# A change to a kernel

A Trainium2 kernel in raw Bass. Each change is traced through the code before it is run; then its result is given, and at the end why.

## The inputs

From the reference program:

~~~python
D_MODEL = 1024
BATCH = 1
SEQ = 128
DEPTH = 2
DEC_BATCH = 1
DEC_SEQ = 512
PAST_LEN = 128
GRID_W = 64
HEAD_DIM = 64
ROPE_BASE = 10000.0
Q_BLOCK = 128
NORM_EPS = 1e-6
NEG_INF = -1e30
DA_HEADS = 4
DA_QK = 32
DA_V = 2 * DA_QK
NA_HEADS = 4
NA_WIN_R = 8
NA_WIN_C = 16
NA_QCOLS = 16
NA_KCOLS = 2 * NA_WIN_C
SW_HEADS = 4
SW_KV_HEADS = 2
SW_WINDOW = 128
SW_BLOCK = SW_WINDOW
MLA_HEADS = 4
MLA_Q_RANK = 256
MLA_KV_RANK = 128
MLA_NOPE = 64
MLA_ROPE = 32
MLA_V = 64
N_BRANCH = 4
BRANCH_WIDTH = D_MODEL // 4
N_EXPERTS = 16
EC_CAPACITY = 2
D_EXPERT = 1024
IN_SIZES = (
    DA_HEADS * 2 * DA_QK, DA_HEADS * 2 * DA_QK, DA_HEADS * DA_V,
    NA_HEADS * HEAD_DIM, NA_HEADS * HEAD_DIM, NA_HEADS * HEAD_DIM,
    SW_HEADS * HEAD_DIM, SW_KV_HEADS * HEAD_DIM, SW_KV_HEADS * HEAD_DIM,
    MLA_Q_RANK, MLA_KV_RANK, MLA_ROPE,
)
IN_DIM = sum(IN_SIZES)
kernel_name = "hybrid_diffusion_prefix_step"
~~~

The reference program's inputs, by name, type and shape:

~~~text
x_prompt: float32 [1, 128, 1024]
x_sample: float32 [1, 512, 1024]
cache_diff_k: float32 [1, 2, 128, 4, 64]
cache_diff_v: float32 [1, 2, 128, 4, 64]
cache_na_k: float32 [1, 2, 128, 4, 64]
cache_na_v: float32 [1, 2, 128, 4, 64]
cache_swa_k: float32 [1, 2, 128, 2, 64]
cache_swa_v: float32 [1, 2, 128, 2, 64]
cache_mla_ckv: float32 [1, 2, 128, 128]
cache_mla_kpe: float32 [1, 2, 128, 32]
c: float32 [1, 1024]
c_ctx: float32 [1024]
w_mod: float32 [2, 1024, 6144]
b_mod: float32 [2, 6144]
g_norm1: float32 [2, 1024]
g_norm2: float32 [2, 1024]
w_in: float32 [2, 1024, 2464]
da_lambda: float32 [2, 4, 32]
da_subln: float32 [2, 64]
na_rpb: float32 [2, 4, 15, 31]
sw_sink: float32 [2, 4]
mla_q_norm: float32 [2, 256]
mla_w_uq: float32 [2, 256, 384]
mla_kv_norm: float32 [2, 128]
mla_w_ukv: float32 [2, 128, 512]
w_gate: float32 [2, 1024, 4096]
w_branch: float32 [2, 4, 256, 1024]
w_out: float32 [2, 1024, 1024]
w_router: float32 [2, 1024, 16]
w_e_gate: float32 [2, 16, 1024, 1024]
w_e_up: float32 [2, 16, 1024, 1024]
w_e_down: float32 [2, 16, 1024, 1024]
g_final: float32 [1024]
~~~

## The kernel

This version passes the check below. Parts that the changes do not touch are left out, as marked.

~~~python
import math
from contextlib import ExitStack
import numpy as np
import concourse.bass as bass
from concourse import mybir
F32 = mybir.dt.float32
F32R = mybir.dt.float32r
U32 = mybir.dt.uint32
ALU = mybir.AluOpType
ACT = mybir.ActivationFunctionType
AX = mybir.AxisListType
D, L, P = 1024, 2, 128
# ... lines 13 to 15 left out
KD = D // P
GRID_W, HEADS, HD, DQK = 64, 4, 64, 32
NOPE, ROPE_D = 64, 32
DM_ = NOPE + ROPE_D
# ... lines 20 to 29 left out
NW = 512
KC = 2
NQ = KD // KC
RING = 8
HIGH = 4
WIN_N = [512, 512, 512, 512, IN_DIM - 2048]
N_MOD = 6 * D // NW
NG_IN, NG_GATE = 5, 8
CH_MOD = NQ * N_MOD * L
# ... lines 39 to 49 left out
def plan_units():
    units, passes = [], 0
    for bi, (br, b) in enumerate(BLOCKS):
        for hh in range(1 if br == "D" else 2):
            for m in range(T):
                head = b if br == "D" else 2 * b + hh
# ... lines 56 to 61 left out
                n = 2 if br == "A" else 1
                if br == "D":
                    rows = [(0, DM_)]
                elif br == "A":
                    rows = [(64 * hh, 32), (64 * hh + 32, 32)]
                else:
                    rows = [(64 * hh, 64)]
                units.append(dict(bi=bi, br=br, b=b, hh=hh, m=m, head=head, kb=kb, rows=rows,
# ... lines 70 to 77 left out
SCALE = {"A": DQK ** -0.5, "B": HD ** -0.5, "C": HD ** -0.5, "D": DM_ ** -0.5}
# ... lines 79 to 82 left out
A_UNITS = [i for i, u in enumerate(UNITS) if u["br"] == "A"]
B_UNITS = [i for i, u in enumerate(UNITS) if u["br"] == "B"]
N_C = sum(1 for u in UNITS if u["br"] == "C")
C_BEFORE = [sum(1 for u in UNITS[:i] if u["br"] == "C") for i in range(N_UNIT + 1)]
ADDS = [sum(1 for r in range(q) if r // T % 4) for q in range(8 * T + 1)]
A_BEFORE = [sum(1 for a in A_UNITS if a < i) for i in range(N_UNIT + 1)]
TAIL_BEFORE = [sum(1 for u in UNITS[:i] if len(u["kb"]) > 4) for i in range(N_UNIT + 1)]
def segments(u):
# ... lines 91 to 94 left out
    for k0, n in runs:
        a, w = k0 * P, n * P
        while w:
            s = min(w, NW - col % NW)
            out.append((col, a, s))
            col, a, w = col + s, a + s, w - s
    return out
def chunk_no(l, c):
    return CH_MOD + l * CH_LAYER + c
def width_of(g):
    c = (g - CH_MOD) % CH_LAYER
    return WIN_N[-1] if CH_MOD <= g < N_CHUNKS and CH_IN - NQ <= c < CH_IN else NW
# ... lines 107 to 112 stand in the diff
                cache_swa_v, cache_mla_ckv, cache_mla_kpe, c, c_ctx, w_mod, b_mod, g_norm1, g_norm2, w_in,
                da_lambda, da_subln, na_rpb, sw_sink, mla_q_norm, mla_w_uq, mla_kv_norm, mla_w_ukv, w_gate,
                w_branch, w_out, w_router, w_e_gate, w_e_up, w_e_down, g_final,
                k_ident, k_rope, k_mask_na, k_mask_sw,
                y_prompt, y_sample, new_diff_k, new_diff_v, new_na_k, new_na_v, new_swa_k, new_swa_v,
                new_mla_ckv, new_mla_kpe):
    ctx = ExitStack()
    with ctx:
        def sb(name, shape, dt=F32):
            return ctx.enter_context(nc.sbuf_tensor(name, shape, dt))
        def sem(name):
            return ctx.enter_context(nc.semaphore(name))
        x_dram = nc.dram_tensor("x_resid", (T * P, D), F32, kind="Internal").ap()
        xn_dram = nc.dram_tensor("x_normed", (T * P, D), F32, kind="Internal").ap()
        mod_dram = nc.dram_tensor("mod_rows", (L, 2, 6 * D), F32, kind="Internal").ap()
# ... lines 128 to 131 left out
        ring = sb("ring", [P, RING, KC, NW])
        low = over("low", [P, RING, KC, NW], ring_at, 0)
        high = sb("high", [P, HIGH, KC, NW], F32R)
        hT = [sb("hT_high", [P, KD, T * P], F32R), sb("hT_low", [P, KD, T * P], F32R)]
        WORK_N = T * IN_DIM
        work_at = nc.sbuf_base
        work = sb("work", [P, WORK_N])
        ATT_N = 2 * KD * T * P
        att_at = nc.sbuf_base
        att = sb("att", [P, ATT_N])
        u = work[:, :].rearrange("p (m n) -> p m n", m=T)
        merged = work[:, 0:T * D].rearrange("p (m n) -> p m n", m=T)
        mergedT = [over("mergedT_high", [P, KD, T * P], work_at, 5120), over("mergedT_low", [P, KD, T * P], att_at, 0)]
        sig = work[:, 5120:5120 + SIG * NW].rearrange("p (b n) -> p b n", b=SIG)
        gtmp = work[:, 11264:12288].rearrange("p (b n) -> p b n", b=2)
        xt = work[:, 0:T * D].rearrange("p (b n) -> p b n", b=T)
        xn_work = work[:, 5120:7168].rearrange("p (b n) -> p b n", b=2)
        xn_att = att[:, 8192:10240].rearrange("p (b n) -> p b n", b=2)
        sq = work[:, 10240:11264]
        xe = work[:, 0:2048].rearrange("p (b n) -> p b n", b=2)
        xeT = [over("xeT_high", [P, 2, KD, CAP], work_at, 2048), over("xeT_low", [P, 2, KD, CAP], work_at, 3328)]
        hid = work[:, 4608:5632]
        sil = work[:, 5632:6656].rearrange("p (b n) -> p b n", b=2)
        hidT = [over("hidT_high", [P, KD, CAP], work_at, 6656), over("hidT_low", [P, KD, CAP], work_at, 7296)]
        ybuf = work[:, 7936:9984].rearrange("p (b n) -> p b n", b=2)
        affT = work[0:NE, 10240:10240 + T * P]
# ... lines 158 to 167 left out
        oT = [over("oT_high", [P, KD, T * P], att_at, 0), over("oT_low", [P, KD, T * P], att_at, 5120)]
# ... lines 169 to 176 left out
        ident = sb("ident", [P, P])
        w_uq = sb("w_uq", [P, 2, HEADS * DM_])
        w_ukv = sb("w_ukv", [P, 512])
        w_r = sb("w_r", [P, KD, NE])
        w_r2 = [sb("w_r_high", [P, KD, NE], F32R), sb("w_r_low", [P, KD, NE], F32R)]
        qn_b = sb("qn_b", [P, QR])
        kvn_b = sb("kvn_b", [P, KVR])
        lam_b = sb("lam_b", [P, 128])
        sub_b = sb("sub_b", [P, HD])
        sink_b = sb("sink_b", [P, HEADS])
        rtmp = sb("rtmp", [P, 512])
# ... lines 188 to 202 stand in the diff
        s20, v20, r20 = st[:, 50:70], st[:, 70:90], st[:, 90:110]
        mx, negm, sm = st[:, 110:118], st[:, 118:126], st[:, 126:134]
        rinv, cmap, es = st[:, 134:142], st[:, 142:146], st[:, 154:158]
        lam, neglam = st[:, 148:150], st[:, 150:151]
        lg = sb("lg", [P, T, NE])
        lgs = sb("lgs", [P, 2, T])
        top_v = sb("top_v", [NE, CAP])
# ... lines 210 to 216 left out
        ps = [ctx.enter_context(nc.psum_tensor(f"bank{i}", [P, 1024], F32)) for i in range(4)]
        def bank(i, a=0, b=NW):
            return ps[i // 2][:, NW * (i % 2) + a:NW * (i % 2) + b]
        const_in = sem("const_in")
        ring_full = [sem(f"ring_full{i}") for i in range(RING)]
        ring_used = sem("ring_used")
# ... lines 223 to 231 stand in the diff
        var_ready, sd_ready, xn_ready = sem("var_ready"), sem("sd_ready"), sem("xn_ready")
        norm_tr, norm_high, norm_low = sem("norm_tr"), sem("norm_high"), sem("norm_low")
        u_full, u_act, u_dve = sem("u_full"), sem("u_act"), sem("u_dve")
        c_var, c_sd, cn_ready = sem("c_var"), sem("c_sd"), sem("cn_ready")
        kpe_ready = sem("kpe_ready")
        rope_a = sem("rope_a")
# ... lines 238 to 267 left out
        pe_held, pool_held = sem("pe_held"), sem("pool_held")
# ... lines 269 to 272 left out
        BUF = 2
# ... lines 274 to 281 left out
        def w_chunk(w, n0, width, kq):
            return w.rearrange("(k p) n -> p k n", p=P)[:, kq * KC:(kq + 1) * KC, n0:n0 + width]
        def three(out, lhs, rhs_high, rhs_low, start, stop):
            nc.tensor.matmul(out, lhs[0], rhs_high, start=start, stop=False)
            nc.tensor.matmul(out, lhs[0], rhs_low, start=False, stop=False)
            return nc.tensor.matmul(out, lhs[1], rhs_high, start=False, stop=stop)
        def u_counts(l, g):
            return 13 * l + g // 2 + 1, 12 * l + (g + 1) // 2
        def k_src(br, b, kb):
            if br == "A":
# ... lines 292 to 295 left out
        def v_src(un, kb):
            h = un["head"]
            if un["br"] == "D":
# ... lines 299 to 301 left out
            cv, off = {"A": (c_va, AV), "B": (c_vb, BV), "C": (c_vc, CV)}[un["br"]]
            return cv[:, 64 * h:64 * h + 64] if kb == 0 else u[:, kb - 1, off + 64 * h:off + 64 * h + 64]
        def gain_col(l, w, k, m):
            a = ((l * 2 + w) * KD + k) * 2 + (1 if m < TS else 0)
            return amod[:, a:a + 1]
        def shift_col(l, w, k, m):
            a = ((l * 6 + 3 * w) * KD + k) * 2 + (1 if m < TS else 0)
            return modcol[:, a:a + 1]
        block = ctx.enter_context(nc.Block())
        @block.sync
        def _(sp):
            sp.dma_start(ident[:, :], k_ident).then_inc(const_in, 16)
            with nc.allow_non_contiguous_dma("columns of small vectors"):
                sp.dma_start(cT[:, 0, :], c_ctx.rearrange("(k p) -> p k", p=P)).then_inc(const_in, 16)
                sp.dma_start(cT[:, 1, :], c[0].rearrange("(k p) -> p k", p=P)).then_inc(const_in, 16)
                for w, g in ((0, g_norm1), (1, g_norm2)):
                    for l in range(L):
                        sp.dma_start(gn_col[:, 2 * l + w, :], g[l].rearrange("(k p) -> p k", p=P)).then_inc(const_in, 16)
            sp.dma_start(rope[:, :, :], k_rope.rearrange("(m p) n -> p m n", p=P)).then_inc(const_in, 16)
            sp.dma_start(mask_na[:, :], k_mask_na).then_inc(const_in, 16)
            sp.dma_start(mask_sw[:, :, :], k_mask_sw).then_inc(const_in, 16)
            def fill(slot, src, used, width=NW):
# ... lines 324 to 338 stand in the diff
                    sp.wait_ge(lg_full, l)
                    sp.wait_ge(on_ready, T * l)
                row = lambda a: a.rearrange("(a n) -> a n", a=1)
                small = [
                    (qn_b[:, :], row(mla_q_norm[l]).broadcast_to([P, QR])),
                    (kvn_b[:, :], row(mla_kv_norm[l]).broadcast_to([P, KVR])),
                    (lam_b[:, :], da_lambda[l].rearrange("a n -> (a n)").rearrange("(a n) -> a n", a=1).broadcast_to([P, 128])),
                    (sub_b[:, :], row(da_subln[l]).broadcast_to([P, HD])),
                    (sink_b[:, :], row(sw_sink[l]).broadcast_to([P, HEADS])),
# ... lines 348 to 352 left out
                for dst, src in small:
                    sp.dma_start(dst, src).then_inc(small_in, 16)
                if l:
                    sp.wait_ge(xe_tr, 2 * NE * (l - 1) + 2)
# ... lines 357 to 366 left out
                ]:
                    sp.dma_start(dst, src).then_inc(small_in, 16)
                n = 0
                def cache_out():
                    sp.wait_ge(u_act, 13 * (l + 1))
                    sp.wait_ge(u_dve, 12 * (l + 1))
                    sp.wait_ge(cn_ready, T * (l + 1))
                    for dst, src in [(new_mla_ckv[0, l], u[:, T - 1, DCKV:DCKV + KVR]), (new_mla_kpe[0, l], u[:, T - 1, DKPE:DKPE + ROPE_D])] + [
# ... lines 375 to 377 left out
                        sp.dma_start(dst, src).then_inc(kv_out, 16)
                def dense(w, n0, width=NW, chunks=NQ):
                    nonlocal n
                    for kq in range(chunks):
                        if n == CH_IN + RING:
                            cache_out()
                        g = chunk_no(l, n)
                        fill(g % RING, w_chunk(w, n0, width, kq), g - RING + 1, width)
                        n += 1
                for j in range(NG_IN):
                    dense(w_in[l], j * NW, WIN_N[j])
                for j in range(NG_GATE):
                    half, br = j // 4, j % 4
                    dense(w_gate[l], br * D + half * NW)
                    dense(w_branch[l, br], half * NW, chunks=1)
                for j in range(2):
                    dense(w_out[l], j * NW)
                g0 = chunk_no(l, CH_DENSE)
                def matrix(w, n, g, i):
                    for c in range(2 * NQ):
                        half, kq = divmod(c, NQ)
                        src = w[l].rearrange("e (k p) n -> p e k n", p=P)[
                            :, bass.ds(n, 1), kq * KC:(kq + 1) * KC, half * NW:(half + 1) * NW]
                        fill((g + c) % RING, src.rearrange("p e k n -> p (e k) n"), i * (2 * CH_EXP) + (g + c - RING + 1))
# ... lines 402 to 408 left out
                with sp.Fori(0, LOOPED) as i:
# ... lines 410 to 413 left out
            for j in range(HIGH):
                g = N_CHUNKS + j
                fill(g % RING, w_chunk(w_e_down[L - 1, NE - 1], 0, NW, j), g - RING + 1)
        @block.tensor
        def _(pe):
            mm, tr = nc.tensor.matmul, nc.tensor.transpose
            def split_done(g, i=None):
                s, n = (low_pool, LOW_POOL[g]) if by_pool(g) else (low_dve, LOW_DVE[g])
                if i is None:
                    pe.wait_ge(s, n)
                else:
                    pe.wait_ge(s, i * (2 * CH_EXP // 4 * (1 if by_pool(g) else 3)) + n)
            def turn4(dst, src, done):
                for k in range(4):
                    ins = tr(dst(k), src(k), ident[:, :])
# ... lines 429 to 458 stand in the diff
                    t = T * q + m
                    pe.wait_ge(xn_ready, t + 1)
                    if m >= 2:
                        pe.wait_ge(norm_low, 2 * (t - 1))
                    for half in range(2):
                        b = banks + 2 * (m % 2) + half
# ... lines 465 to 469 left out
                def w_in_part(n, m, kq):
                    q, g = T * n + m, chunk_no(l, NQ * n + kq)
                    for k in range(KC):
                        kk = kq * KC + k
                        ins = three(bank(q % 8, 0, WIN_N[n]), [t[:, kk, m * P:(m + 1) * P] for t in hT],
                                    high[:, g % HIGH, k, 0:WIN_N[n]], low[:, g % RING, k, 0:WIN_N[n]], kk == 0, kk == KD - 1)
                    if kq == NQ - 1 and m < T - 1:
                        ins.then_inc(u_full, 1)
                    if m == T - 1:
                        ins.then_inc(ring_used, 1)
# ... lines 480 to 500 left out
                for m in range(T + 1):
# ... lines 502 to 509 left out
                    tr(bank(b, 2 * P, 3 * P), u[:, m, DCKV:DCKV + P] if m < T else c_ckv, ident[:, :])
                    if m < T:
                        for k in range(2):
                            tr(bank(b, k * P, (k + 1) * P), u[:, m, DCQ + k * P:DCQ + (k + 1) * P], ident[:, :])
                    tr(bank(b, 3 * P, 4 * P)[0:DM_, :], u[:, m, DRQ:DRQ + DM_] if m < T else c_kpe, ident[:, :]).then_inc(ct_tr, 1)
# ... lines 515 to 604 left out
                for j in range(NG_GATE):
                    for kq in range(NQ + 1):
                        g = chunk_no(l, CH_IN + (NQ + 1) * j + kq)
                        split_done(g)
                        for m in range(T):
# ... lines 610 to 614 left out
                            for k in range(KC):
                                kk = kq * KC + k
# ... lines 617 to 626 left out
                        ins.then_inc(ring_used, 1)
# ... lines 628 to 635 left out
                def w_out_part(half, m, kq):
                    g = chunk_no(l, CH_DENSE - 2 * NQ + NQ * half + kq)
                    for k in range(KC):
                        kk = kq * KC + k
# ... lines 640 to 643 left out
                    if m == T - 1:
                        ins.then_inc(ring_used, 1)
# ... lines 646 to 677 left out
                tr(bank(3, NE, 2 * NE)[0:CAP, :], top_f[:, :], ident[0:NE, 0:NE]).then_inc(topT_tr, 1)
                def rows_turn(b, fills):
                    pe.wait_ge(xe_in[b], fills)
                    for half in range(2):
                        for k in range(4):
                            kk = 4 * half + k
# ... lines 684 to 688 left out
                def matrix(g, i, first, stat, before=()):
                    for c in range(2 * NQ):
# ... lines 691 to 694 left out
                        for k in range(KC):
                            kk = (c % NQ) * KC + k
                            ins = three(bank(first + c // NQ)[0:CAP, :], stat(kk), high[:, (g + c) % HIGH, k, :],
                                        low[:, (g + c) % RING, k, :], kk == 0, kk == KD - 1)
                        ins.then_inc(ring_used, 1)
                def expert(e, i, last=False):
# ... lines 701 to 704 left out
                    def turn_hid():
                        for half in range(2):
                            pe.wait_ge(hid_ready, n_exp * 2 + (half + 1 + BUF))
                            for k in range(4):
                                kk = 4 * half + k
                                ins = tr(bank(6 + half, k * CAP, (k + 1) * CAP), hid[0:CAP, kk * P:(kk + 1) * P], ident[0:CAP, 0:CAP])
# ... lines 711 to 715 left out
                    rows_of = lambda b: lambda kk: [t[:, b, kk, :] for t in xeT]
# ... lines 717 to 723 left out
                    matrix(g + (2 if last else 4) * NQ, i, 4, lambda kk: [t[:, kk, :] for t in hidT], [(0, hid_in(0)), (2, hid_in(1))])
                pe.wait_ge(xe_ready, 2 * NE * l + 2)
                matrix(g0, 0, 0, lambda kk: [t[:, 0, kk, :] for t in xeT])
                with pe.Fori(0, LOOPED) as i:
# ... lines 728 to 732 left out
        def _(act):
            A = nc.scalar.activation
            def split_high(g, i=None):
                if i is None:
                    act.wait_ge(ring_full[g % RING], 16 * (g // RING + 1))
                    if g >= HIGH:
                        act.wait_ge(ring_used, g - HIGH + 1)
                else:
                    act.wait_ge(ring_full[g % RING], i * (16 * 2 * CH_EXP // RING) + 16 * (g // RING + 1))
                    act.wait_ge(ring_used, i * (2 * CH_EXP) + (g - HIGH + 1))
                w = width_of(g)
                A(high[:, g % HIGH, :, 0:w], ring[:, g % RING, :, 0:w], ACT.Copy).then_inc(high_done, 1)
# ... lines 745 to 770 stand in the diff
                def std(q, m):
                    t = T * q + m
                    act.wait_ge(var_ready, t + 1)
                    A(sd[:, m:m + 1], var[:, m:m + 1], ACT.Sqrt).then_inc(sd_ready, 1)
                def modulate(q, m, banks):
                    t = T * q + m
                    for half in range(2):
                        act.wait_ge(norm_tr, 2 * t + half + 1)
                        b = banks + 2 * (m % 2) + half
                        for k in range(4):
                            kk = 4 * half + k
                            ins = A(bank(b, k * P, (k + 1) * P), bank(b, k * P, (k + 1) * P), ACT.Identity,
                                    bias=shift_col(l, q % 2, kk, m), scale=gain_col(l, q % 2, kk, m))
# ... lines 784 to 791 left out
                for n in range(NG_IN):
                    for kq in range(NQ):
                        g = chunk_no(l, NQ * n + kq)
                        if kq == NQ - 1:
                            for m in range(T):
                                q = T * n + m
                                if q % 2 == 0:
                                    if m < T - 1:
                                        act.wait_ge(u_full, (T - 1) * (NG_IN * l + n) + m + 1)
                                    else:
                                        act.wait_ge(ring_used, g + 1)
                                    A(u[:, m, n * NW:n * NW + WIN_N[n]], bank(q % 8, 0, WIN_N[n]), ACT.Copy).then_inc(u_act, 1)
                        split_high(g + HIGH)
                act.wait_ge(c_var, l + 1)
                A(r10, v10, ACT.Sqrt).then_inc(c_sd, 1)
                for m in range(T + 1):
# ... lines 808 to 810 left out
                    if m < T:
                        A(cqT[:, :, m * P:(m + 1) * P], bank(b, 0, 2 * P).rearrange("p (k n) -> p k n", k=2), ACT.Copy)
                    A(ckvT[:, at:at + P], bank(b, 2 * P, 3 * P), ACT.Copy)
                    for z in range(2):
                        ins = A(kT[NOPE:DM_, z, at:at + P], bank(b, 3 * P, 4 * P)[NOPE:DM_, :], ACT.Copy)
                    ins.then_inc(ct_ev, 1)
                for z in range(3):
                    act.wait_ge(vm_full, 3 * l + z + 1)
                    A(vmla[:, 2 * z:2 * z + 2, :], bank(z).rearrange("p (k n) -> p k n", k=2), ACT.Copy).then_inc(vm_ev, 1)
                act.wait_ge(lam_z, l + 1)
                A(lam, lam, ACT.Exp).then_inc(lam_e, 1)
# ... lines 822 to 839 left out
                for ui in range(N_UNIT + 2):
# ... lines 841 to 853 left out
                    if 1 <= ui <= N_UNIT:
# ... lines 855 to 859 left out
                        A(probT[:, v % 2, 0:w], ps[2][:, 0:w], ACT.Copy).then_inc(t_act, 1)
# ... lines 861 to 863 left out
                A(r20, v20, ACT.Sqrt).then_inc(on_sd, 1)
# ... lines 865 to 868 left out
                for j in range(NG_GATE):
                    for kq in range(NQ + 1):
                        g = chunk_no(l, CH_IN + (NQ + 1) * j + kq)
                        if kq == NQ - 1:
                            for m in range(T):
# ... lines 874 to 876 left out
                                else:
                                    act.wait_ge(ring_used, g + 1)
                                if q >= SIG:
                                    act.wait_ge(g_mul, NG_GATE * T * l + q - SIG + 1)
                                A(sig[:, q % SIG, :], bank(q % SIG), ACT.Sigmoid).then_inc(g_sig, 1)
# ... lines 882 to 886 left out
                A(w_r2[0][:, :, :], w_r[:, :, :], ACT.Copy).then_inc(wr_high, 1)
# ... lines 888 to 897 left out
                A(lg[:, :, :], lg[:, :, :], ACT.Exp).then_inc(lg_exp, 1)
# ... lines 899 to 903 left out
                def silu(half, n, used):
                    act.wait_ge(ring_used, used)
                    act.wait_ge(hid_ready, n * 2 + BUF)
                    A(sil[0:CAP, half, :], bank(half)[0:CAP, :], ACT.Silu).then_inc(silu_ready, 1)
                def expert(e, i, last=False):
                    n_exp = i * 2 + (NE * l + e)
                    for j in range((4 if last else 6) * NQ):
# ... lines 911 to 919 left out
                        split_high(g + HIGH, i)
                rows_high(0, 2 * NE * l)
                for j in range(CH_GATE0):
                    if j == NQ:
                        silu(0, NE * l, g0 + NQ)
                    split_high(g0 + j + HIGH)
                silu(1, NE * l, g0 + CH_GATE0)
                with act.Fori(0, LOOPED) as i:
# ... lines 928 to 931 left out
            for m in range(T):
                act.wait_ge(var_ready, T * 2 * L + m + 1)
                A(sd[:, m:m + 1], var[:, m:m + 1], ACT.Sqrt).then_inc(sd_ready, 1)
        @block.vector
        def _(dve):
            V = nc.vector
            steps = [0]
            def then(ins):
                steps[0] += 1
                ins.then_inc(dve_step, 1)
                dve.wait_ge(dve_step, steps[0])
            def split_low(g):
                if by_pool(g):
                    return
                dve.wait_ge(high_done, g + 1)
                w = width_of(g)
                V.tensor_tensor(low[:, g % RING, :, 0:w], ring[:, g % RING, :, 0:w], high[:, g % HIGH, :, 0:w].bitcast(F32),
                                ALU.subtract).then_inc(low_dve, 1)
            def low_part(dst, src, top, done):
                V.tensor_tensor(dst, src.rearrange("p (k n) -> p k n", k=4), top.bitcast(F32), ALU.subtract).then_inc(done, 1)
            def backwards(ap):
                dims = [list(d) for d in ap.ap]
                step, n = dims[-1]
                return bass.AP(ap.tensor, ap.offset + step * (n - 1), dims[:-1] + [[-step, n]])
            def rope_tile(X, cos, sin, tmp, heads, q):
                t = tmp.rearrange("p (h a j q) -> p h a j q", h=heads, a=2, j=2)
                for j in range(2):
                    s = sin.rearrange("p (o a j q) -> p o a j q", o=1, a=2, j=2)[:, :, :, j, :].broadcast_to([P, heads, 2, q])
                    then(V.tensor_tensor(t[:, :, :, j, :], X[:, :, :, 1 - j, :], s, ALU.mult))
                flat = X.rearrange("p h a j q -> p h (a j q)")
                cc = cos.rearrange("p (o n) -> p o n", o=1).broadcast_to([P, heads, 4 * q])
                then(V.tensor_tensor(flat, flat, cc, ALU.mult))
# ... lines 964 to 997 stand in the diff
                    V.scalar_tensor_tensor(
                        out=amod[:, (l * 2 + w) * KD * 2:(l * 2 + w + 1) * KD * 2].rearrange("p (k g) -> p k g", g=2),
                        in0=modcol[:, a:a + KD * 2].rearrange("p (k g) -> p k g", g=2), scalar=1.0,
                        in1=gn_col[:, l * 2 + w, :].rearrange("p (k o) -> p k o", o=1).broadcast_to([P, KD, 2]),
                        op0=ALU.add, op1=ALU.mult).then_inc(amod_ready, 1)
            dve.wait_ge(amod_ready, 2 * L)
            def stats(q, m, last=False):
                t = T * q + m
                then(V.tensor_tensor_reduce(sq, xt[:, m, :], xt[:, m, :], 1.0, 0.0, ALU.mult, ALU.add, ss[:, m:m + 1]))
                V.tensor_scalar(var[:, m:m + 1], ss[:, m:m + 1], 1.0 / D, EPS, ALU.mult, ALU.add).then_inc(var_ready, 1)
# ... lines 1008 to 1026 left out
            for l in range(L):
# ... lines 1028 to 1034 left out
                for n in range(NG_IN):
                    for kq in range(NQ):
                        g = chunk_no(l, NQ * n + kq)
                        if kq == NQ - 1:
                            for m in range(T):
                                q = T * n + m
                                if q % 2:
                                    if m < T - 1:
                                        dve.wait_ge(u_full, (T - 1) * (NG_IN * l + n) + m + 1)
                                    else:
                                        dve.wait_ge(ring_used, g + 1)
                                    V.tensor_copy(u[:, m, n * NW:n * NW + WIN_N[n]], bank(q % 8, 0, WIN_N[n])).then_inc(u_dve, 1)
                        split_low(g + HIGH)
                dve.wait_ge(small_in, 16 * N_SMALL * (l + 1))
                for m in range(T):
# ... lines 1050 to 1052 left out
                    then(V.tensor_tensor_reduce(sqs, u[:, m, DCQ:DCQ + QR], u[:, m, DCQ:DCQ + QR], 1.0, 0.0, ALU.mult, ALU.add, s10[:, 2 * m:2 * m + 1]))
                    then(V.tensor_tensor_reduce(sqs[:, 0:KVR], u[:, m, DCKV:DCKV + KVR], u[:, m, DCKV:DCKV + KVR], 1.0, 0.0, ALU.mult, ALU.add, s10[:, 2 * m + 1:2 * m + 2]))
                then(V.tensor_scalar(v10[:, 0:10:2], s10[:, 0:10:2], 1.0 / QR, EPS, ALU.mult, ALU.add))
                V.tensor_scalar(v10[:, 1:10:2], s10[:, 1:10:2], 1.0 / KVR, EPS, ALU.mult, ALU.add).then_inc(c_var, 1)
# ... lines 1057 to 1068 left out
                V.tensor_tensor_reduce(rtmp2[:, 32:64], lam_b[:, 64:96], lam_b[:, 96:128], 1.0, 0.0, ALU.mult, ALU.add, lam[:, 1:2]).then_inc(lam_z, 1)
# ... lines 1070 to 1090 left out
                def combine(v):
# ... lines 1092 to 1097 left out
                    V.scalar_tensor_tensor(out=prob[:, p1 % 4, 0:w], in0=prob[:, p2 % 4, 0:w], scalar=cmap[:, v % 4:v % 4 + 1],
                                           in1=prob[:, p1 % 4, 0:w], op0=ALU.mult, op1=ALU.add).then_inc(w_ready, 1)
# ... lines 1100 to 1157 left out
                V.tensor_scalar(v20, s20, 1.0 / HD, EPS, ALU.mult, ALU.add).then_inc(on_var, 1)
# ... lines 1159 to 1171 left out
                for j in range(NG_GATE):
                    half, br = divmod(j, 4)
                    for kq in range(NQ + 1):
                        g = chunk_no(l, CH_IN + (NQ + 1) * j + kq)
                        if kq == NQ:
                            for m in range(T):
# ... lines 1178 to 1181 left out
                                else:
                                    dve.wait_ge(ring_used, g + 1)
# ... lines 1184 to 1197 left out
                V.tensor_tensor(w_r2[1][:, :, :], w_r[:, :, :], w_r2[0][:, :, :].bitcast(F32), ALU.subtract).then_inc(wr_ready, 1)
                def residual(half, m, g):
                    cols = slice(half * NW, (half + 1) * NW)
                    if m < T - 1:
                        dve.wait_ge(wo_full, (T - 1) * (2 * l + half) + m + 1)
                    else:
                        dve.wait_ge(ring_used, g + 1)
# ... lines 1205 to 1230 left out
                V.tensor_tensor(lg[:, :, :], z, col(0), ALU.subtract).then_inc(lg_sub, 1)
# ... lines 1232 to 1247 left out
                V.tensor_scalar(top_f[:, CAP_S:CAP], top_i[:, CAP_S:CAP], float(NS), None, ALU.add).then_inc(top_ready, 1)
# ... lines 1249 to 1257 left out
                def rows_mod(b, turned, base):
                    for half in range(2):
# ... lines 1260 to 1271 left out
                        V.tensor_tensor(s1, s1, h1, ALU.add).then_inc(xe_mod, 1)
# ... lines 1273 to 1277 left out
                def y_half(half, e, used):
                    dve.wait_ge(ring_used, used)
# ... lines 1280 to 1283 left out
                def expert(e, i, last=False, gather=True):
                    n_exp = i * 2 + (NE * l + e)
                    down = (2 if last else 4) * NQ
                    for j in range(down + 2 * NQ):
# ... lines 1288 to 1292 left out
                        if j in (NQ, 2 * NQ):
                            half = j // NQ - 1
                            dve.wait_ge(silu_ready, n_exp * 2 + (half + 1))
                            dve.wait_ge(ring_used, i * (2 * CH_EXP) + g)
                            V.tensor_tensor(hid[0:CAP, half * NW:(half + 1) * NW], sil[0:CAP, half, :], bank(2 + half)[0:CAP, :], ALU.mult).then_inc(hid_ready, 1)
                        if j == 6 and gather:
                            V.tensor_copy(idx_g[:, e, 0:1], idxT[:, bass.ds(i * 2 + (e + 2), 1)]).then_inc(idx_ready, 1)
                        if j == 2 * NQ + 1:
                            dve.wait_ge(added, n_exp + (BUF - 1))
                            V.tensor_copy(gate_c[:, e:e + 1], gateT[:, bass.ds(i * 2 + e, 1)])
                            V.tensor_copy(idx_s[:, e, 0:1], idxT[:, bass.ds(i * 2 + e, 1)]).then_inc(gate_set, 1)
# ... lines 1304 to 1311 left out
                        if not by_pool(g + HIGH):
                            dve.wait_ge(high_done, i * (2 * CH_EXP) + (g + HIGH + 1))
                            V.tensor_tensor(low[:, (g + HIGH) % RING, :, :], ring[:, (g + HIGH) % RING, :, :],
                                            high[:, g % HIGH, :, :].bitcast(F32), ALU.subtract).then_inc(low_dve, 1)
# ... lines 1316 to 1318 left out
                for j in range(CH_GATE0):
                    split_low(g0 + j + HIGH)
                with dve.Fori(0, LOOPED) as i:
# ... lines 1322 to 1330 left out
        def _(pool):
            G = nc.gpsimd
            steps = [0]
            def then(ins):
                steps[0] += 1
                ins.then_inc(pool_step, 1)
                pool.wait_ge(pool_step, steps[0])
            def rope_tile(X, cos, sin, tmp, heads, q):
                t = tmp.rearrange("p (h a j q) -> p h a j q", h=heads, a=2, j=2)
                for j in range(2):
                    s = sin.rearrange("p (o a j q) -> p o a j q", o=1, a=2, j=2)[:, :, :, j, :].broadcast_to([P, heads, 2, q])
                    then(G.tensor_tensor(t[:, :, :, j, :], X[:, :, :, 1 - j, :], s, ALU.mult))
                flat = X.rearrange("p h a j q -> p h (a j q)")
                cc = cos.rearrange("p (o n) -> p o n", o=1).broadcast_to([P, heads, 4 * q])
# ... lines 1345 to 1352 stand in the diff
                if l:
                    pool.wait_ge(y_out, 16 * NE * l)
                    pool.wait_ge(xe_tr, 2 * NE * l)
                for m in range(T):
                    pool.dma_start(xt[:, m, :], tok_in(l, m)).then_inc(x_in[m], 16)
                for m in range(TS):
                    a, d = u_counts(l, 4 * T + m)
# ... lines 1360 to 1372 left out
                for b in range(2):
# ... lines 1374 to 1376 left out
                    for h in range(2):
                        for r in range(2):
                            off = ((l * HEADS + 2 * b + h) * 15 + 1 - r) * 127
                            src = bass.AP(rpb_dram.tensor, off, [[1, GRID_W], [127, 14], [1, GRID_W]])
                            pool.dma_start(na_tab[64 * r:64 * r + 64, h, :].rearrange("p (j n) -> p j n", n=GRID_W), src).then_inc(natab_in, 16)
                n = 0
                for q in range(NG_GATE * T):
                    j, m = divmod(q, T)
# ... lines 1385 to 1389 left out
                    dst = merged[:, m, (j // 4) * NW:(j // 4 + 1) * NW]
                    G.tensor_tensor(dst, dst, gtmp[:, q % 2, :], ALU.add).then_inc(g_add, 1)
                    n += 1
                pool.wait_ge(g_mul, NG_GATE * T * (l + 1))
                for g in range(2):
                    pool.dma_start(gate1_b[:, g, :], mod_dram[l, g:g + 1, 2 * D:3 * D].broadcast_to([P, D])).then_inc(gate1_in, 16)
                pool.dma_start(gate2_b[0:CAP_S, :], mod_dram[l, 1:2, 5 * D:6 * D].broadcast_to([CAP_S, D])).then_inc(gate2_in, 16)
                pool.dma_start(gate2_b[CAP_S:CAP, :], mod_dram[l, 0:1, 5 * D:6 * D].broadcast_to([CAP_P, D])).then_inc(gate2_in, 16)
# ... lines 1398 to 1408 left out
                def gather(b, ready):
                    pool.wait_ge(idx_ready, ready)
                    pool.sem_inc(pool_held, 1)
                    pool.indirect_dma_start(out=xe[0:CAP, b, :], out_offset=None, in_=xn_dram,
                                            in_offset=bass.IndirectOffsetOnAxis(ap=idx_g[:, b, 0:1], axis=0)).then_inc(xe_in[b], 16)
                def split_low(g, i=None):
                    n = g + 1 if i is None else i * (2 * CH_EXP) + (g + 1)
                    pool.wait_ge(high_done, n)
                    G.tensor_tensor(low[:, g % RING, :, :], ring[:, g % RING, :, :], high[:, g % HIGH, :, :].bitcast(F32),
                                    ALU.subtract).then_inc(low_pool, 1)
                g0 = chunk_no(l, CH_DENSE) + HIGH - 1
                def expert(e, i, last=False, rows=True):
# ... lines 1421 to 1427 left out
                    pool.sem_inc(pool_held, 1)
                    pool.indirect_dma_start(out=x_dram, out_offset=bass.IndirectOffsetOnAxis(ap=idx_s[:, e, 0:1], axis=0),
                                            in_=ybuf[0:CAP, e, :], in_offset=None, compute_op=ALU.add).then_inc(y_out, 16)
# ... lines 1431 to 1434 left out
                    pool.sem_inc(added, 1)
# ... lines 1436 to 1446 left out
            pool.dma_start(gfin_b, g_final.rearrange("(a n) -> a n", a=1).broadcast_to([P, D])).then_inc(gfin_in, 16)
# ... lines 1448 to 1483 left out
    return np.eye(P, dtype=np.float32), rope, np.ascontiguousarray(np.concatenate([na, na], axis=0)[:, ::-1]), sw
# ... lines 1485 to 1499 left out
~~~

## The check

Each version is built for the chip and then run in the instruction-level simulator with its race detector on. The run must end, and the outputs must be finite and agree with the reference within bounds. A version can fail by a data race, a semaphore race, a deadlock, NaN or inf, wrong values, a read of memory that it has not written, or a refusal by the build. The simulator fills memory that was never written with NaN and refuses most reads of bytes that still belong to an earlier tile.

## Change 1, to the kernel above

~~~diff
--- before.py
+++ after.py
@@ -107,6 +107,7 @@
 def by_pool(g):
     l, c = divmod(g - CH_MOD, CH_LAYER)
     return g >= CH_MOD and g % 4 == 3 and (c >= CH_DENSE or (c < HIGH and l > 0))
+MOD_COLS = [sum(1 for r in range(q) if r % 3 < 2) for q in range(6 * L + 1)]
 LOW_POOL = [sum(map(by_pool, range(g + 1))) for g in range(N_CHUNKS + HIGH)]
 LOW_DVE = [g + 1 - LOW_POOL[g] for g in range(N_CHUNKS + HIGH)]
 def hybrid_step(nc, x_prompt, x_sample, cache_diff_k, cache_diff_v, cache_na_k, cache_na_v, cache_swa_k,
@@ -188,15 +189,16 @@
         rtmp2 = sb("rtmp2", [P, 128])
         rpad = sb("rpad", [HEADS * 15, 127])
         rraw = sb("rraw", [HEADS * 15, 31])
-        modcol_all = sb("modcol", [P, 8 + L * 6 * KD * 2])
-        modcol = modcol_all[:, 8:]
+        modcol = sb("modcol", [P, L * 6 * KD * 2])
         amod = sb("amod", [P, L * 2 * KD * 2])
         gn_col = sb("gn_col", [P, L * 2, KD])
         cT = sb("cT", [P, 2, KD])
         csf = sb("csf", [P, KD, 2])
-        csT = [sb("csT_high", [P, KD, 2], F32R), sb("csT_low", [P, KD, 2], F32R)]
-        bm = work[0:2, 10240:11264].rearrange("p (b n) -> p b n", b=2)
-        modrow = work[0:2, 11264:12288].rearrange("p (b n) -> p b n", b=2)
+        csT = sb("csT", [P, KD, 4], F32R)
+        modsum = work[0:2, 7168:8192]
+        bm = work[0:4, 8192:10240].rearrange("p (b n) -> p b n", b=2)
+        modrow = work[0:4, 10240:12288].rearrange("p (b n) -> p b n", b=2)
+        pair_sum = sb("pair_sum", [4, 2])
         st = sb("st", [P, 160])
         ss, var, sd, rstd = st[:, 0:5], st[:, 5:10], st[:, 10:15], st[:, 15:20]
         s10, v10, r10 = st[:, 20:30], st[:, 30:40], st[:, 40:50]
@@ -223,9 +225,10 @@
         high_done, low_dve, low_pool = sem("high_done"), sem("low_dve"), sem("low_pool")
         small_in = sem("small_in")
         bm_full = [sem(f"bm_full{i}") for i in range(2)]
-        cs_ready = sem("cs_ready")
+        cs_ready, bm_zero, pair_ready = sem("cs_ready"), sem("bm_zero"), sem("pair_ready")
         mod_row, mod_tr, mod_col = sem("mod_row"), sem("mod_tr"), sem("mod_col")
-        mod_out = [sem(f"mod_out{i}") for i in range(2)]
+        mod_sum, mod_out = sem("mod_sum"), sem("mod_out")
+        sum_ready = sem("sum_ready")
         amod_ready = sem("amod_ready")
         x_in = [sem(f"x_in{i}") for i in range(T)]
         mod_done = sem("mod_done")
@@ -324,15 +327,13 @@
                 if used is not None:
                     sp.wait_ge(ring_used, used)
                 sp.dma_start(ring[:, slot, :, 0:width], src).then_inc(ring_full[slot], 16)
-            for l in range(L):
-                w3 = w_mod[l].rearrange("(k p) n -> p k n", p=P)
-                if l == 0:
-                    for j in range(RING):
-                        fill(j, w_chunk(w_mod[0], j // NQ * NW, NW, j % NQ), None)
-                with sp.Fori(1 if l == 0 else 0, N_MOD // 2) as i:
-                    for j in range(2 * NQ):
-                        fill(j, w3[:, (j % NQ) * KC:(j % NQ + 1) * KC, bass.ds((i * 2 + j // NQ) * NW, NW)],
-                             i * (2 * NQ) + (l * NQ * N_MOD + j - RING + 1))
+            for g in range(CH_MOD):
+                q, k = divmod(g, KD)
+                l, s = divmod(q, 6)
+                if g >= RING:
+                    sp.wait_ge(ring_used, g - RING + 1)
+                sp.dma_start(ring[:, g % RING, :, :].rearrange("p h n -> p (h n)"),
+                             w_mod[l, k * P:(k + 1) * P, s * D:(s + 1) * D]).then_inc(ring_full[g % RING], 16)
             for l in range(L):
                 if l:
                     sp.wait_ge(ot_tr, 2 * T * l)
@@ -429,30 +430,43 @@
                 ins.then_inc(done, 1)
             pe.wait_ge(const_in, 16 * N_CONST)
             pe.wait_ge(cs_ready, 4)
-            pe.sem_inc(mod_tr, BUF - 1)
-            def cols(j, row):
-                pe.wait_ge(mod_row, row + BUF)
-                pe.wait_ge(mod_col, row + (BUF - 1))
-                pe.sem_inc(pe_held, 1)
-                for b in range(4):
-                    ins = tr(bank(2 + j, 2 * b, 2 * b + 2), modrow[:, j, b * P:(b + 1) * P], ident[0:2, 0:2])
-                ins.then_inc(mod_tr, 1)
-            for l in range(L):
-                with pe.Fori(0, N_MOD // 2) as i:
-                    def rows(j):
-                        for kq in range(NQ):
-                            c = NQ * j + kq
-                            pe.wait_ge(low_dve, i * (2 * NQ) + (l * NQ * N_MOD + c + 1))
-                            for k in range(KC):
-                                kk = kq * KC + k
-                                ins = three(bank(j)[0:2, :], [t[:, kk, :] for t in csT], high[:, c % HIGH, k, :], low[:, c % RING, k, :],
-                                            kk == 0, kk == KD - 1)
-                            ins.then_inc(ring_used, 1)
-                    for j in range(2):
-                        rows(j)
-                        cols(1 - j, i * 2 + (l * N_MOD + j))
-            cols(1, L * N_MOD)
-            pe.wait_ge(mod_col, L * N_MOD + 1 + BUF)
+            pe.wait_ge(pair_ready, 1)
+            def mod_rows(q):
+                for k in range(KD):
+                    g = KD * q + k
+                    pe.wait_ge(low_dve, g + 1)
+                    if k == 0 and q >= 2:
+                        pe.wait_ge(mod_row, q - 1)
+                    for h in range(2):
+                        b = 2 * (q % 2) + h
+                        if k:
+                            mm(bank(b)[0:2, :], csT[:, k, 0:2], low[:, g % RING, h, :], start=False, stop=False, skip_group_check=True)
+                        ins = mm(bank(b)[0:4, :], csT[:, k, :], high[:, g % HIGH, h, :], start=(k == 0), stop=(k == KD - 1))
+                        if k == 0:
+                            ins = mm(bank(b)[0:2, :], csT[:, k, 0:2], low[:, g % RING, h, :], start=False, stop=False, skip_group_check=True)
+                    ins.then_inc(ring_used, 1)
+            def mod_tail(q):
+                pe.wait_ge(mod_row, q + 1)
+                if q % 3 < 2:
+                    if MOD_COLS[q] >= 2:
+                        pe.wait_ge(mod_col, MOD_COLS[q] - 1)
+                    for b in range(KD):
+                        ins = mm(bank(4 + MOD_COLS[q] % 2, 2 * b, 2 * b + 2), modrow[:, q % 2, b * P:(b + 1) * P], pair_sum[:, :],
+                                 start=True, stop=True)
+                    ins.then_inc(mod_tr, 1)
+                else:
+                    if q >= 3:
+                        pe.wait_ge(sum_ready, q // 3)
+                    for h in range(2):
+                        ins = mm(bank(6 + h)[0:2, :], pair_sum[:, :], modrow[:, q % 2, h * NW:(h + 1) * NW], start=True, stop=True)
+                    ins.then_inc(mod_sum, 1)
+            for q in range(L * 6):
+                mod_rows(q)
+                if q:
+                    mod_tail(q - 1)
+            mod_tail(L * 6 - 1)
+            pe.wait_ge(mod_col, L * 4)
+            pe.wait_ge(sum_ready, L * 2)
             for l in range(L):
                 q1, q2 = 2 * l, 2 * l + 1
                 def norm_turn(q, m, banks):
@@ -745,26 +759,29 @@
             def high_part(dst, src, done):
                 return A(dst, src.rearrange("p (k n) -> p k n", k=4), ACT.Copy).then_inc(done, 1)
             act.wait_ge(const_in, 16 * N_CONST)
-            for b in range(2):
-                act.sem_inc(mod_out[b], 16)
             for g in range(2):
                 A(csf[:, :, g], cT[:, g, :], ACT.Silu).then_inc(cs_ready, 1)
             act.wait_ge(cs_ready, 2)
-            A(csT[0][:, :, :], csf[:, :, :], ACT.Copy).then_inc(cs_ready, 1)
+            A(csT[:, :, 0:2], csf[:, :, :], ACT.Copy).then_inc(cs_ready, 1)
+            act.wait_ge(bm_zero, 1)
+            def bias_in(q):
+                l, s = divmod(q, 6)
+                act.dma_start(bm[0:2, q % 2, :], b_mod[l:l + 1, s * D:(s + 1) * D].broadcast_to([2, D])).then_inc(bm_full[q % 2], 16)
+            bias_in(0)
             for g in range(HIGH):
                 split_high(g)
-            for l in range(L):
-                with act.Fori(0, N_MOD // 2) as i:
-                    for j in range(2):
-                        act.wait_ge(mod_row, i * 2 + (l * N_MOD + j - 1 + BUF))
-                        act.dma_start(bm[:, j, :], b_mod[l:l + 1, bass.ds((i * 2 + j) * NW, NW)].broadcast_to([2, NW])).then_inc(bm_full[j], 16)
-                        for kq in range(NQ):
-                            g = l * NQ * N_MOD + NQ * j + kq + HIGH
-                            act.wait_ge(ring_full[g % RING], i * 16 + 16 * (g // RING + 1))
-                            act.wait_ge(ring_used, i * (2 * NQ) + (g - HIGH + 1))
-                            A(high[:, g % HIGH, :, :], ring[:, g % RING, :, :], ACT.Copy).then_inc(high_done, 1)
-                        act.wait_ge(mod_row, i * 2 + (l * N_MOD + j + 1 + BUF))
-                        act.dma_start(mod_dram[l][:, bass.ds((i * 2 + j) * NW, NW)], modrow[:, j, :]).then_inc(mod_out[j], 16)
+            for q in range(L * 6):
+                if q + 1 < L * 6:
+                    if q:
+                        act.wait_ge(mod_row, q)
+                    bias_in(q + 1)
+                for k in range(KD):
+                    split_high(KD * q + k + HIGH)
+                if q >= 3 and q % 3 == 0:
+                    act.wait_ge(sum_ready, q // 3)
+                    act.dma_start(mod_dram[(q - 1) // 6][:, (q - 1) % 6 * D:((q - 1) % 6 + 1) * D], modsum).then_inc(mod_out, 16)
+            act.wait_ge(sum_ready, L * 2)
+            act.dma_start(mod_dram[L - 1][:, 5 * D:6 * D], modsum).then_inc(mod_out, 16)
             act.wait_ge(amod_ready, 2 * L)
             for l in range(L):
                 q1, q2 = 2 * l, 2 * l + 1
@@ -964,34 +981,44 @@
                 return V.tensor_tensor(flat, flat, tmp.rearrange("p (h n) -> p h n", h=heads), ALU.add)
             then(V.memset(rpad[:, :], 0.0))
             dve.wait_ge(const_in, 16 * N_CONST)
-            then(V.memset(modrow[:, 1, :], 0.0))
-            dve.sem_inc(mod_row, BUF)
-            dve.sem_inc(mod_col, BUF)
+            V.memset(bm[:, :, :], 0.0).then_inc(bm_zero, 1)
             dve.sem_inc(hid_ready, BUF)
             dve.sem_inc(y_ready, 1)
+            V.tensor_tensor(pair_sum[:, :], ident[0:4, 0:2], ident[0:4, 2:4], ALU.add).then_inc(pair_ready, 1)
             dve.wait_ge(cs_ready, 3)
-            V.tensor_tensor(csT[1][:, :, :], csf[:, :, :], csT[0][:, :, :].bitcast(F32), ALU.subtract).then_inc(cs_ready, 1)
+            V.tensor_tensor(csT[:, :, 2:4], csf[:, :, :], csT[:, :, 0:2].bitcast(F32), ALU.subtract).then_inc(cs_ready, 1)
+            def mod_evac(q):
+                dve.wait_ge(ring_used, KD * (q + 1))
+                dve.wait_ge(bm_full[q % 2], 16 * (q // 2 + 1))
+                if q >= 2:
+                    c = MOD_COLS[q - 1]
+                    dve.wait_ge(mod_tr, c)
+                    dve.wait_ge(mod_sum, q - 1 - c)
+                for h in range(2):
+                    ins = V.tensor_tensor(modrow[:, q % 2, h * NW:(h + 1) * NW], bank(2 * (q % 2) + h)[0:4, :],
+                                          bm[:, q % 2, h * NW:(h + 1) * NW], ALU.add)
+                ins.then_inc(mod_row, 1)
+            def mod_copy(q):
+                if q % 3 < 2:
+                    dve.wait_ge(mod_tr, MOD_COLS[q] + 1)
+                    V.tensor_copy(modcol[:, q * 16:(q + 1) * 16], bank(4 + MOD_COLS[q] % 2, 0, 16)).then_inc(mod_col, 1)
+                else:
+                    dve.wait_ge(mod_sum, q // 3 + 1)
+                    if q >= 3:
+                        dve.wait_ge(mod_out, 16 * (q // 3))
+                    for h in range(2):
+                        ins = V.tensor_copy(modsum[:, h * NW:(h + 1) * NW], bank(6 + h)[0:2, :])
+                    ins.then_inc(sum_ready, 1)
             for g in range(HIGH):
                 split_low(g)
-            for l in range(L):
-                with dve.Fori(0, N_MOD // 2) as i:
-                    for j in range(2):
-                        q0 = l * N_MOD + j
-                        for kq in range(NQ):
-                            g = l * NQ * N_MOD + NQ * j + kq + HIGH
-                            dve.wait_ge(high_done, i * (2 * NQ) + (g + 1))
-                            V.tensor_tensor(low[:, g % RING, :, :], ring[:, g % RING, :, :], high[:, g % HIGH, :, :].bitcast(F32),
-                                            ALU.subtract).then_inc(low_dve, 1)
-                        dve.wait_ge(ring_used, i * (2 * NQ) + (NQ * q0 + NQ))
-                        dve.wait_ge(bm_full[j], i * 16 + 16 * (l * (N_MOD // 2) + 1))
-                        dve.wait_ge(mod_tr, i * 2 + (q0 - 1 + BUF))
-                        dve.wait_ge(mod_out[j], i * 16 + 16 * (l * (N_MOD // 2) + 1))
-                        V.tensor_tensor(modrow[:, j, :], bank(j)[0:2, :], bm[:, j, :], ALU.add).then_inc(mod_row, 1)
-                        dve.wait_ge(mod_tr, i * 2 + (q0 + BUF))
-                        V.tensor_copy(modcol_all[:, bass.ds(i * 16 + q0 * 8, 8)], bank(3 - j, 0, 8)).then_inc(mod_col, 1)
-            dve.wait_ge(mod_tr, L * N_MOD + BUF)
-            V.tensor_copy(modcol[:, (L * N_MOD - 1) * 8:L * N_MOD * 8], bank(3, 0, 8)).then_inc(mod_col, 1)
-            dve.wait_ge(mod_col, L * N_MOD + 1 + BUF)
+            for q in range(L * 6):
+                for k in range(KD):
+                    split_low(KD * q + k + HIGH)
+                mod_evac(q)
+                if q:
+                    mod_copy(q - 1)
+            mod_copy(L * 6 - 1)
+            dve.wait_ge(mod_col, L * 4)
             for l in range(L):
                 for w in range(2):
                     a = (l * 6 + 1 + 3 * w) * KD * 2
@@ -1345,8 +1372,7 @@
                 then(G.tensor_tensor(flat, flat, cc, ALU.mult))
                 return G.tensor_tensor(flat, flat, tmp.rearrange("p (h n) -> p h n", h=heads), ALU.add)
             pool.sem_inc(added, BUF)
-            for b in range(2):
-                pool.wait_ge(mod_out[b], 16 * (L * N_MOD // 2 + 1))
+            pool.wait_ge(mod_out, 16 * 2 * L)
             pool.wait_ge(const_in, 16 * N_CONST)
             for l in range(L):
                 q1, q2 = 2 * l, 2 * l + 1
~~~

### Trace

1. The hunks in order.
 - `MOD_COLS`: a host list of 13 prefix counts.
 - Buffers: `modcol` loses 8 columns. `csT` becomes one [P, 8, 4] F32R tensor. `modsum`, `bm` and `modrow` lie in `work` columns 7168, 8192 and 10240. `pair_sum` [4, 2] is new.
 - Semaphores: `bm_zero`, `pair_ready`, `mod_sum` and `sum_ready` are new, and `mod_out` becomes a single one.
 - SP: 96 fills, each a 128-row by 1024-column slab.
 - PE: `mod_rows` on banks 0-3, `mod_tail` on banks 4-7.
 - ACT: bias loads, high splits, `modsum` stores.
 - DVE: `bm` memset, `pair_sum`, low splits, `mod_evac`, `mod_copy`.
 - Pool: one wait, `mod_out` >= 64.

2. Space and extents. `IN_DIM` = 768+768+512+416 = 2464, so `WORK_N` = 12320. `modrow` ends at 12288 and the three views are disjoint. `csT` takes 128 bytes per partition, as the two old tensors did. `modcol` gives back 32 bytes and `pair_sum` asks for 8 of data. Semaphores grow by three; the total cannot be formed from the printed lines.

3. Chunk count. `CH_MOD` = 4*12*2 = 96 and 6*L*KD = 96. Fill g writes slot g%8 after `ring_used` >= g-7, which means chunk g-8 was consumed. `ring[...]` viewed as `(h n)` puts columns 0-511 in h=0 and 512-1023 in h=1. Row k*P+p matches `csf[:, k, g]`, loaded by `"(k p) -> p k"`. `split_high` waits for `ring_used` >= g-3, so `high[g%4]` is free. The high and low splits both run to g = 99, as the removed loops did. For g = 96..99, `by_pool` is false because l = 0, so `low_dve` reaches exactly g+1.

4. Arithmetic. `csT[:, k, :]` has columns high, high, low, low. With the high weights, rows 0-1 give high*high and rows 2-3 give low*high. The two-row matmul adds high*low to rows 0-1. `pair_sum` = `ident[0:4, 0:2]` + `ident[0:4, 2:4]` is two stacked 2x2 identities, so it adds row r to row r+2. All three products are kept. Bias lands on rows 0-1 only and rows 2-3 of `bm` are zero, so it counts once.

5. Can the two-row matmuls damage the four-row group? At k=0 the four-row one goes first with `start=True`. The Trainium skill's PSUM page says that this clears the bits of the bank in the written quadrant and sets those of the columns written. Rows 0-3 are one quadrant and all 512 columns are written, so the following `start=False` accumulates. For k>=1 both accumulate, and the closing `stop` is on the last four-row matmul at k=7. All four rows hold data from k=0, so there is no stale partial sum.

6. `mod_tail` columns: out[128, 2] = `modrow[4, 128]`.T @ `pair_sum[4, 2]`, both F32 from partition 0, at columns 2b. Each is a complete group; a later `start` in the bank clears bits, not data. DVE copies 16 columns to `modcol[q*16...]`. The reader's index `((l*6+3*w)*KD+k)*2+g` equals q*16+2k+g. Parts with s = 2 and 5 are not copied, but amod and the shifts use s = 1, 4 and 0, 3. The gate parts go out as `pair_sum`.T @ `modrow`, [2, 512] per half.

7. First trips for a cycle. PE rows(0) needs `low_dve` 8. DVE's q=0 loop splits 4..11, the last needing `high_done` 12 and so `ring_used` 8, which PE gives after chunk 7. `mod_evac(0)` needs `ring_used` 8 and `bm_full[0]` 16; both come. ACT q=1 waits `mod_row` 1, loads bias 2 into slot 0, then splits 12..19. PE rows(1) needs `low_dve` 16, given by DVE before `mod_evac(1)`. PE then does tail(0), and DVE's `mod_copy(0)` finds `mod_tr` 1. Rows(2) waits `mod_row` 1. Nothing closes a loop.

8. Middle trip, q=3. ACT splits up to 35, then waits `sum_ready` 1. DVE splits up to 35 without needing more from ACT; `mod_evac(3)` needs `ring_used` 32, `bm_full[1]` 32 (bias 3 was issued in ACT's q=2), `mod_tr` 2 and `mod_sum` 0. `mod_copy(2)` needs `mod_sum` 1, from tail(2) after rows(3). Then `sum_ready` is 1 and ACT stores q-1 = 2, columns 2D:3D. The indices 5 and 8 follow at q=6 and 9.

9. Last trip. `mod_evac(11)` needs c = `MOD_COLS[10]` = 7 and `mod_sum` 3, which is tails 0..9. `mod_copy(11)` waits `mod_sum` 4 and `mod_out` 48; the stores at q=3, 6, 9 supply 48. ACT waits `sum_ready` 4 and stores 5D:6D. The total of 64 meets Pool's 16*2*L. `mod_col` ends at 8 = L*4, `sum_ready` at 4.

10. Reuse of banks and rows. Banks 0-3: rows(q) waits `mod_row` >= q-1, so evac(q-2) is over. Column banks: tail(3) has `MOD_COLS` 2, writes bank 4 and waits `mod_col` 1, copy(0); tail(4) writes bank 5 and waits 2. Banks 6-7: tail(5) waits `sum_ready` 1. `modrow[q%2]`: evac(q) waits for the counts of all tails through q-2. Increments on only the last instruction of a pair lean on order within one engine: the skill's TensorE page says matmuls complete in program order, and its PSUM page calls the VectorE queue strict FIFO.

11. `bm`: the memset increments `bm_zero`, ACT waits for it before the first bias DMA, and evac waits for that DMA, so DVE's read of rows 2-3 is ordered through that chain. bias_in(q+1) follows `mod_row` >= q. At most one DMA per `bm_full` semaphore is in flight. The same holds for `mod_out`, since each new `modsum` content waits for the previous store.

12. Removed waits. The old `modrow` memset and pre-increments go together with their offset counts; `cs_ready` still reaches 4 before PE reads `csT`, and `pair_ready` covers `pair_sum`. DVE reads `ident` after `const_in`. The next users of `work` are Pool's `xt` loads, held by `mod_out` 64. That implies the last `modsum` store, copy(11), tail(11) and every earlier evacuation, so `sq` over `modrow` is safe too. SP's early small loads are partly left out; they fill tiles used beside `u`, which spans all of `work`.

13. Weighing. No fault was found. The riskiest new access is the mixed two-row and four-row accumulation in banks 0-3; the `start=(k == 0)` matmul placed first at k=0 closes it, with `skip_group_check=True` on the narrower ones. The builder's treatment of that mix is the remaining doubt. The forecast is a pass.

Verdict before the run: it passes the check (chance of passing: 87 in 100).

### Result

The version passed the check. It also gave the right result on a Trainium2 chip.

## Why change 1 passed

A near version failed with a semaphore race:

~~~text
SemaphoreRace: Activation (I-12240) waits for semaphore $116 cs_ready >= 2, which can be met by Activation (I-12237) (incremented it to 1), Activation (I-12238) (incremented it to 2) and also by Activation (I-12237) (incremented it to 1), DVE (I-16029) (incremented it to 3): on hardware the wait may pass after either.
~~~

From that version to this one:

~~~diff
--- before.py
+++ after.py
@@ -226,5 +226,5 @@
         small_in = sem("small_in")
         bm_full = [sem(f"bm_full{i}") for i in range(2)]
-        cs_ready, bm_zero = sem("cs_ready"), sem("bm_zero")
+        cs_ready, bm_zero, pair_ready = sem("cs_ready"), sem("bm_zero"), sem("pair_ready")
         mod_row, mod_tr, mod_col = sem("mod_row"), sem("mod_tr"), sem("mod_col")
         mod_sum, mod_out = sem("mod_sum"), sem("mod_out")
@@ -430,5 +430,6 @@
                 ins.then_inc(done, 1)
             pe.wait_ge(const_in, 16 * N_CONST)
-            pe.wait_ge(cs_ready, 5)
+            pe.wait_ge(cs_ready, 4)
+            pe.wait_ge(pair_ready, 1)
             def mod_rows(q):
                 for k in range(KD):
@@ -439,6 +440,9 @@
                     for h in range(2):
                         b = 2 * (q % 2) + h
-                        mm(bank(b)[0:4, :], csT[:, k, :], high[:, g % HIGH, h, :], start=(k == 0), stop=False)
-                        ins = mm(bank(b)[0:2, :], csT[:, k, 0:2], low[:, g % RING, h, :], start=False, stop=(k == KD - 1), skip_group_check=True)
+                        if k:
+                            mm(bank(b)[0:2, :], csT[:, k, 0:2], low[:, g % RING, h, :], start=False, stop=False, skip_group_check=True)
+                        ins = mm(bank(b)[0:4, :], csT[:, k, :], high[:, g % HIGH, h, :], start=(k == 0), stop=(k == KD - 1))
+                        if k == 0:
+                            ins = mm(bank(b)[0:2, :], csT[:, k, 0:2], low[:, g % RING, h, :], start=False, stop=False, skip_group_check=True)
                     ins.then_inc(ring_used, 1)
             def mod_tail(q):
@@ -981,6 +985,6 @@
             dve.sem_inc(hid_ready, BUF)
             dve.sem_inc(y_ready, 1)
-            V.tensor_tensor(pair_sum[:, :], ident[0:4, 0:2], ident[0:4, 2:4], ALU.add).then_inc(cs_ready, 1)
-            dve.wait_ge(cs_ready, 4)
+            V.tensor_tensor(pair_sum[:, :], ident[0:4, 0:2], ident[0:4, 2:4], ALU.add).then_inc(pair_ready, 1)
+            dve.wait_ge(cs_ready, 3)
             V.tensor_tensor(csT[:, :, 2:4], csf[:, :, :], csT[:, :, 0:2].bitcast(F32), ALU.subtract).then_inc(cs_ready, 1)
             def mod_evac(q):
~~~

`cs_ready` is where this could most easily have broken. ACT's two Silu instructions raise it to 2, and `act.wait_ge(cs_ready, 2)` guards the copy from `csf` to `csT`. DVE builds `pair_sum` with nothing ordering it after those Silus.

In the near version that DVE instruction ended in `.then_inc(cs_ready, 1)`. The message lists Activation (I-12237) plus DVE (I-16029) as a second way to meet `cs_ready >= 2`, besides both Activations. The DVE id is likely the `pair_sum` add: the other DVE increment, on the low half of `csT`, stood behind `dve.wait_ge(cs_ready, 4)`. The wait would then not prove that the second Silu had finished.

Here `.then_inc(pair_ready, 1)` takes that increment away. Only the Silus can bring `cs_ready` to 2, ACT's copy brings 3, and DVE's subtract, behind `dve.wait_ge(cs_ready, 3)`, brings 4. PE waits for 4 and, separately, for `pair_ready` 1. The deciding rule comes from the message: a wait must not be satisfiable by a second set of increments that leaves out one it counts.

The near version also ordered the matmuls differently; its message says nothing about that, and the effect is not run.

The trace in hindsight. The forecast was right. Steps 7 to 11 decided the pass: recounted, `mod_evac(3)` needs `ring_used` 32 and `bm_full[1]` 32, `mod_evac(11)` needs `mod_tr` 7 and `mod_sum` 3, and `mod_out` ends at 64.

Step 12 is thin where the near version failed. It checks that `cs_ready` reaches 4 and that `pair_ready` covers `pair_sum`, but not which increments can meet ACT's wait for 2. Step 13 named the mixed accumulation as the riskiest place instead. Its doubt about the builder and the mixed two-row and four-row groups is settled for this order: the version built, passed and gave the right result on the chip. Step 12's remark on SP's early small loads rested partly on left-out lines.

To carry over. When a change adds a producer on another engine to a setup handshake, check every intermediate wait on that semaphore for which increments can meet it, not only the final total; where the increments are equal, as on `cs_ready`, a producer that such a wait does not count, and that is ordered neither after the wait nor after the increments it counts, needs such an order, its own semaphore, or a wait raised to count it too.
